# A change to a kernel

A Trainium2 kernel in raw Bass. Each change is traced through the code before it is run; then its result is given, and at the end why.

## The inputs

From the reference program:

~~~python
D_MODEL = 1024
BATCH = 1
SEQ = 256
DEPTH = 2
DEC_BATCH = 8
DEC_SEQ = 4
PAST_LEN = 256
PAGE_SIZE = 128
NSA_HEADS = 8
NSA_KV_HEADS = 2
NSA_GROUP = NSA_HEADS // NSA_KV_HEADS
HEAD_DIM = 64
NSA_WIDTH = NSA_HEADS * HEAD_DIM
KV_WIDTH = NSA_KV_HEADS * HEAD_DIM
CMP_BLOCK = 32
CMP_STRIDE = 16
CMP_HIDDEN = 128
SEL_BLOCK = 64
SEL_TOP_N = 16
SEL_FORCE = 1e4
WINDOW = 512
WIN_Q_BLOCK = 128
SEL_Q_BLOCK = 64
REL_BUCKETS = 32
REL_MAX_DIST = 128
M_HEADS = 4
M_HEAD_DIM = 128
M_WIDTH = M_HEADS * M_HEAD_DIM
CONV_W = 4
M_CHUNK = 64
D_FF = 2816
N_EXPERTS = 8
TOP_K = 2
MOE_BLOCK = 128
EPS = 1e-6
IN_WIDTHS = (NSA_WIDTH, KV_WIDTH, KV_WIDTH, KV_WIDTH, KV_WIDTH, KV_WIDTH, KV_WIDTH, 3 * NSA_HEADS, M_WIDTH, M_WIDTH, 2 * M_HEADS, D_MODEL, D_MODEL)
IN_COLS = NSA_WIDTH + 6 * KV_WIDTH + 3 * NSA_HEADS + 2 * M_WIDTH + 2 * M_HEADS + 2 * D_MODEL
kernel_name = 'nsa_mlstm_gated_hybrid_step'
~~~

The reference program's inputs, by name, type and shape:

~~~text
x_prompt: float32 [1, 256, 1024]
x_sample: float32 [8, 4, 1024]
cache_cmp_kv: float32 [2, 20, 128, 2, 2, 64]
cache_slc_kv: float32 [2, 20, 128, 2, 2, 64]
cache_win_kv: float32 [2, 8, 256, 2, 2, 64]
state_mlstm_C: float32 [2, 8, 4, 128, 128]
state_mlstm_n: float32 [2, 8, 4, 128]
state_mlstm_m: float32 [2, 8, 4]
state_mlstm_conv: float32 [2, 8, 3, 512]
page_table: int32 [8, 2]
rel_bias_table: float32 [32, 8]
norm_mix: float32 [2, 1024]
norm_ffn: float32 [2, 1024]
norm_final: float32 [1024]
w_in: float32 [2, 1024, 4384]
cmp_pe: float32 [2, 2, 32, 64]
cmp_w1: float32 [2, 2, 32, 64, 128]
cmp_w2: float32 [2, 2, 128, 64]
m_conv_w: float32 [2, 4, 512]
m_conv_b: float32 [2, 512]
m_qkv: float32 [2, 3, 4, 128, 128]
m_gate_bias: float32 [2, 2, 4]
m_norm: float32 [2, 512]
w_up_a: float32 [2, 512, 1024]
w_up_b: float32 [2, 512, 1024]
w_out: float32 [2, 1024, 1024]
ffn_w1: float32 [1, 1024, 2816]
ffn_w3: float32 [1, 1024, 2816]
ffn_w2: float32 [1, 2816, 1024]
moe_router: float32 [1, 1024, 8]
moe_w1: float32 [1, 8, 1024, 2816]
moe_w3: float32 [1, 8, 1024, 2816]
moe_w2: float32 [1, 8, 2816, 1024]
~~~

## The kernel

This version passes the check below. Parts that the changes do not touch are left out, as marked.

~~~python
from contextlib import ExitStack
import numpy as np
import concourse.bass as bass
from concourse import mybir
ALU = mybir.AluOpType
ACT = mybir.ActivationFunctionType
F32 = mybir.dt.float32
I32 = mybir.dt.int32
AX = mybir.AxisListType
P = 128
D = 1024
KD = D // P
T = 256
NB, TS = 8, 4
NS = NB * TS
N = T + NS
ROWS = (P, P, NS)
PAST = 256
H, KVH, HD = 8, 2, 64
G = H // KVH
MH, MD = 4, 128
EPS = 1e-6
NBUCKET, MAX_DIST = 32, 128
NC_BLK = 15
FF = 2816
NE = 8
NEG = -1e30
DIM0 = 259
WB = 544
OFF_KV = 512
OFF_G = OFF_KV + 768
OFF_U = OFF_G + 24
OFF_O = OFF_U + 512
OFF_IF = OFF_O + 512
OFF_GA = OFF_IF + 8
OFF_GB = OFF_GA + D
KV_HALF = 396
UE = T + 3 + NB * 7
NITEM = 12
MOE = 1
FCH = FF // 256
def constants():
    cols = {}
    parts = []
    def put(name, a):
        a = np.asarray(a, np.float32)
        full = np.zeros((P, a.shape[1]), np.float32)
        full[:a.shape[0]] = a
        cols[name] = (sum(p.shape[1] for p in parts), a.shape[1])
        parts.append(full)
    r = np.arange(P)
    put("ident", np.eye(P))
    put("rev", np.eye(P)[::-1])
    put("ones", np.ones((P, P)))
    put("causal", np.where(r[:, None] > r[None, :], -NEG, 0.0))
    q = np.arange(NS)
    same = q[:, None] // TS == q[None, :] // TS
    put("causal_s", np.where(same & (q[:, None] <= q[None, :]), 0.0, -NEG))
    put("headsel", np.repeat(np.eye(MH), P, axis=1))
    start = np.ones(N)
    first = np.concatenate([[0], T + TS * np.arange(NB)])
    start[first] = 0.0
    put("keep", np.tile(start, (MH, 1)))
    put("reset", np.tile(np.where(start == 0.0, NEG, 0.0), (MH, 1)))
    put("hrow", np.repeat(np.eye(H), 16, axis=0))
    put("cvalid", np.stack([r >= 31, np.ones(P)], axis=1))
    put("bsel", np.repeat(np.eye(NB), TS, axis=0))
    put("iota", np.tile(r, (P, 1)))
    put("tri", np.where(r[:, None] < r[None, :], 1.0, 0.0))
    e = np.arange(NE)
    put("elow", np.tile((e[None, :] < e[:, None]).astype(np.float32).reshape(1, 64), (P, 1)))
    put("etri", (e[:, None] < e[None, :]).astype(np.float32))
    put("valid", np.stack([np.ones(P), np.ones(P), r < NS], axis=1))
    put("item", np.tile(np.arange(NITEM), (NE, 1)))
    put("eidx", e[:, None])
    keep_cols = sum(p.shape[1] for p in parts)
    sel = np.zeros((H, TS, P))
    for row in range(P):
        sel[row % H, (row // H) % TS, row] = 1.0
    put("rowsel", sel.reshape(H, TS * P))
    dist = DIM0 - np.arange(WB)
    d = np.maximum(dist, 0)
    exact = NBUCKET // 2
    logp = exact + (np.log(np.maximum(d, 1).astype(np.float32) / exact)
                    / np.float32(np.log(MAX_DIST / exact)) * (NBUCKET - exact)).astype(np.int32)
    bucket = np.where(d < exact, d, np.minimum(logp, NBUCKET - 1))
    put("bucket", (bucket[None, :] == np.arange(NBUCKET)[:, None]).astype(np.float32))
    put("future", np.tile(np.where(dist < 0, NEG, 0.0), (H, 1)))
    own = np.zeros((P, 2, NS))
    for tile in range(2):
        for row in range(P):
            own[row, tile] = np.where(np.arange(NS) // TS == tile * 4 + row // 32, 0.0, NEG)
    put("own", own.reshape(P, 2 * NS))
    return np.ascontiguousarray(np.concatenate(parts, axis=1)), cols, keep_cols
CONST, CC, NKEEP = constants()
class Event:
    def __init__(self, sem, per, first=0, n=None):
        self.sem, self.per, self.first, self.n = sem, per, first, per if n is None else n
    def at(self, l, k=None):
        return l * self.per + self.first + (self.n if k is None else k)
    def steps(self, *counts):
        firsts = [sum(counts[:i]) for i in range(len(counts))]
        return [Event(self.sem, self.per, f, n) for f, n in zip(firsts, counts)]
def build(nc, a, outs):
    with ExitStack() as ctx:
        ctx.enter_context(nc.allow_non_contiguous_dma(reason="small state vectors"))
        NCOL = CONST.shape[1]
        SLOT = 6144
        MIX = 4160
        XN, YN = 4620, 4608
        TOT = 53100
        arena = ctx.enter_context(nc.sbuf_tensor("arena", [P, TOT], F32))
        pos = [0]
        def take(n, at=None):
            if at is None:
                at = pos[0]
                pos[0] += n
                assert pos[0] <= TOT, pos[0]
            return arena[:, at:at + n]
        cst = take(NKEEP)
        def c(name):
            o, n = CC[name]
            if o + n <= NKEEP:
                return cst[:, o:o + n]
            return cset[:, o - NKEEP:o - NKEEP + n]
# ... lines 126 to 128 left out
        gbias = take(4)
        biasP = take(H * T).rearrange("p (h x) -> p h x", h=H)
        biasC = take(2 * H * NC_BLK).rearrange("p (m h n) -> p m h n", m=2, h=H)
        biasS = take(2 * N).rearrange("p (m x) -> p m x", m=2)
        biasSc = take(NC_BLK)
        small = take(160)
        pti = ctx.enter_context(nc.sbuf_tensor("pages", [1, 16], I32))
        itemi = ctx.enter_context(nc.sbuf_tensor("items", [1, 16], I32))
        ring0 = pos[0]
        take(3 * SLOT)
        slot = [take(SLOT, ring0 + s * SLOT) for s in range(3)]
        gap = [ring0 + s * SLOT + MIX for s in range(3)]
        work0 = pos[0]
        qT_at = pos[0]
# ... lines 143 to 154 left out
        Y_at = pos[0]
# ... lines 156 to 168 left out
        PT = take(1024, B_at + 1024).rearrange("p (i r k x) -> p i r k x", i=2, r=2, k=2)
# ... lines 170 to 187 left out
        RT = take(3 * P).rearrange("p (m r) -> p m r", m=3)
        R = take(N)
# ... lines 190 to 210 left out
        tab = take(8, ring0 + 2 * SLOT + 2700)
        vrow = take(2 * P, ring0 + 2 * SLOT + 2720)
        xtok = take(3 * D, work0).rearrange("p (m c) -> p m c", m=3)
        Lh = take(H * 384, work0 + 3 * D).rearrange("p (h x) -> p h x", h=H)
        gT = take(22 * N, X_at).rearrange("p (f n) -> p f n", f=22)
        sil = take(2 * 2 * N, B_at).rearrange("p (i f n) -> p i f n", i=2, f=2)
        mpos = [work0]
        def mtake(n):
            mpos[0] += n
            assert mpos[0] <= Y_at
            return take(n, mpos[0] - n)
        h2 = mtake(3 * D).rearrange("p (m c) -> p m c", m=3)
        Xg = mtake(D).rearrange("p (k s) -> p k s", k=KD)
        yS = mtake(D)
        Sel = mtake(3 * P).rearrange("p (m s) -> p m s", m=3)
        SelG = mtake(3 * P).rearrange("p (m s) -> p m s", m=3)
        SelT = mtake(N)
        sl = mtake(512).rearrange("p (i x) -> p i x", i=2)
        gm = mtake(512).rearrange("p (i x) -> p i x", i=2)
        gTm = mtake(512).rearrange("p (i f x) -> p i f x", i=2, f=2)
        posT = mtake(N)
        gateT = mtake(N)
        gt = mtake(192).rearrange("p (m e j) -> p m e j", m=3, e=NE)
        eq = mtake(192).rearrange("p (m e j) -> p m e j", m=3, e=NE)
        lg, rank, sel, gate, gx, posm = (mtake(24).rearrange("p (m e) -> p m e", m=3) for _ in range(6))
        posI, gateI = (mtake(3 * NITEM).rearrange("p (m w) -> p m w", m=3) for _ in range(2))
# ... lines 237 to 257 left out
        ps = ctx.enter_context(nc.psum_tensor("ps", [P, 8, 512], F32))
        scr = nc.dram_tensor("bias_scratch", (H, WB), F32)
        gscr = nc.dram_tensor("gate_scratch", (2, NS, 24), F32)
        scr, gscr = scr.ap(), gscr.ap()
        def ev(name, per=1):
            return Event(ctx.enter_context(nc.semaphore(name)), per)
        wl = [ev(f"weights_in_{s}", 10) for s in range(3)]
# ... lines 265 to 314 left out
        st_kv, st_state = ev("st_kv", 16 * 12), ev("st_state", 16 * 8)
        st_win = ev("st_win", 16)
        ff_pe, ff_sil, ff_g = ev("ff_pe", 22), ev("ff_silu", 22), ev("ff_g", 22)
        fy_pe, fy_ev = ev("fy_pe", 8), ev("fy_ev", 8)
        lg_pe, pos_pe, nb_pe, tp_pe, it_pe = ev("route_tensor", 5).steps(1, 1, 1, 1, 1)
        lgx_d, sel_d, pos_d, nb_d, items = ev("route_vector", 5).steps(1, 1, 1, 1, 1)
        h2_ev, lgx_a, tp_ev = ev("route_scalar", 3).steps(1, 1, 1)
        g_sel, g_pe, g_ev, m_h, m_sil, m_g, m_t, m_gT, mo_pe, yS_ev, cmb_pe, cmb_ev = (ev(n) for n in (
            "m_select", "m_gather", "m_gather_ev", "m_hidden", "m_silu", "m_gated", "m_turned", "m_turned_ev", "m_out",
            "m_y_ev", "m_combine", "m_combined"))
        V_MIX, V_FFN, V_FIN, V_CW, V_CB, V_MN, V_PE = 0, 16, 32, 40, 72, 80, 88
        ident, ones, rev = c("ident"), c("ones"), c("rev")
        headsel = c("headsel").rearrange("p (h x) -> p h x", h=MH)
        hq = T // P
        def sview(t, h):
            return uext[:, h, T + 3:UE].rearrange("p (b x) -> p b x", b=NB)
        def pslot(s, k, n):
            return slot[s][:, 0:k * n].rearrange("p (k n) -> p k n", k=k)
        def loaded(s, u, l):
            return 48 * (u + 1) + (80 * (l + 1) if s == 0 else 0)
        def mixer_in(l, j):
            return loaded(j % 3, 10 * l + j // 3, l)
        block = ctx.enter_context(nc.Block())
        @block.sync
        def _(sp):
# ... lines 340 to 355 left out
            def put(s, pieces):
                for dst, src in pieces:
                    sp.dma_start(dst, src).then_inc(wl[s].sem, 16)
            def split(dst, src, cuts):
                return [(dst[:, i:j, :], src[:, i:j, :]) for i, j in zip(cuts[:-1], cuts[1:])]
            def mixer_chunk(l, j):
# ... lines 362 to 401 left out
            for l in range(2):
# ... lines 403 to 433 left out
                else:
                    sp.wait_ge(f_pe.sem, f_pe.at(1, 8))
                    sp.wait_ge(wo_pe.sem, wo_pe.at(1, 8))
                    sp.wait_ge(items.sem, items.at(0))
                    n_items = sp.value_load(itemi[0:1, NITEM:NITEM + 1], min_val=1, max_val=NITEM)
                    with sp.Fori(0, n_items) as w:
                        e = sp.value_load(itemi[0:1, bass.ds(w, 1)], min_val=0, max_val=NE - 1)
                        w1 = a["moe_w1"][0, e].rearrange("(k p) f -> p k f", p=P)
                        w3 = a["moe_w3"][0, e].rearrange("(k p) f -> p k f", p=P)
                        w2 = a["moe_w2"][0, e].rearrange("(f p) d -> p f d", p=P)
                        for ch in range(FCH):
                            sp.wait_ge(mo_pe.sem, FCH * w + (ch - 2 + FCH if ch >= 3 else (10, 11, 9)[ch]))
                            s = ch % 3
                            m = pslot(s, 16, 256)
                            put(s, [(m[:, 0:8, :], w1[:, :, 256 * ch:256 * ch + 256]),
                                    (m[:, 8:16, :], w3[:, :, 256 * ch:256 * ch + 256]),
                                    (slot[s][:, 4096:6144].rearrange("p (f d) -> p f d", f=2), w2[:, 2 * ch:2 * ch + 2, :])])
        @block.tensor
        def _(pe):
            def mm(out, lhsT, rhs, start=True, stop=True):
                return nc.tensor.matmul(out, lhsT, rhs, start=start, stop=stop)
            def tr(out, x):
                k = x.shape[0]
                return nc.tensor.transpose(out, x, ident[0:k, 0:k])
            def norm(idx):
                pe.wait_ge(sq_ev.sem, sq_ev.at(idx))
                for k in range(KD):
                    i = mm(ps[:, 0, 0:N], ones, hT[:, k, :], k == 0, k == KD - 1)
                i.then_inc(ss_pe0.sem, 1)
# ... lines 463 to 466 left out
            tr(ps[:, 2, 0:P], vrow[:, 0:P])
            tr(ps[:, 2, P:P + 24], vrow[0:24, P:2 * P]).then_inc(vt_pe0.sem, 1)
            pe.wait_ge(w8_ev.sem, w8_ev.at(0))
            rs = c("rowsel").rearrange("p (t r) -> p t r", t=TS)
# ... lines 471 to 496 left out
            for l in range(2):
# ... lines 498 to 507 left out
                pe.wait_ge(h_ev.sem, h_ev.at(2 * l))
                pe.wait_ge(wl[0].sem, mixer_in(l, 0))
                w = pslot(0, KD, 512)
                for g in range(G):
# ... lines 512 to 516 left out
                for f in range(2):
                    pe.wait_ge(wl[(1 + f) % 3].sem, mixer_in(l, 1 + f))
                    w = pslot(1 + f, KD, KV_HALF)
                    for m in range(3):
# ... lines 521 to 525 left out
                        i.then_inc(kv_pe.sem, 1)
                pe.wait_ge(wl[0].sem, mixer_in(l, 3))
                w = pslot(0, KD, 512)
                for h in range(MH):
# ... lines 530 to 535 left out
                    m.then_inc(u_pe.sem, 1)
                pe.wait_ge(wl[1].sem, mixer_in(l, 4))
                w = pslot(1, KD, 520)
                for h in range(MH):
# ... lines 540 to 555 left out
                m.then_inc(kt_pe.sem, 1)
                pe.wait_ge(wl[0].sem, mixer_in(l, 6))
                qkv = slot[0][:, 0:1536].rearrange("p (t h e) -> p t h e", t=3, h=MH)
                cw2 = slot[0][:, 1536:1664].rearrange("p (v d) -> p v d", v=2)
# ... lines 560 to 616 left out
                def scores(i):
                    q, h = i // H, i % H
                    v, g, ext = h // G, h % G, (q + 1) * P
                    if i >= 2:
                        pe.wait_ge(sa_ev.sem, sa_ev.at(l, i - 1))
                    for r in range(2):
                        m = mm(ps[:, 4 + i % 2, r * T:r * T + ext], qT[64 * v:64 * v + 64, g, q * P:q * P + P],
                               kTp[64 * v:64 * v + 64, r, 0:ext])
                    m.then_inc(s_pe.sem, 1)
                def turn(i):
                    q = i // H
                    pe.wait_ge(p_ev.sem, p_ev.at(l, i + 1))
                    if i >= 2:
                        pe.wait_ge(pt_ev.sem, pt_ev.at(l, i - 1))
                    for r in range(2):
                        for k in range(q + 1):
                            m = tr(ps[:, 6 + i % 2, (2 * r + k) * P:(2 * r + k + 1) * P], Pb[:, i % 2, r, k * P:k * P + P])
                    m.then_inc(t_pe.sem, 1)
# ... lines 635 to 724 left out
                def gates(h):
                    if h >= 1:
                        pe.wait_ge(md_ev.sem, md_ev.at(l, h))
                        pe.wait_ge(ma_ev.sem, ma_ev.at(l, h))
                    mm(ps[:, 6, 0:N], headsel[0:MH, h, :], Mrow[0:MH, :])
                    mm(ps[:, 7, 0:T], mkT[:, h, 0:P], mqT[:, h, 0:T])
                    mm(ps[:, 7, T:T + P], mkT[:, h, P:T], mqT[:, h, P:T])
                    mm(ps[0:NS, 7, 384:416], mkT[:, h, T:N], mqT[:, h, T:N]).then_inc(mb_pe.sem, 1)
# ... lines 733 to 773 left out
                m.then_inc(no_pe.sem, 1)
                pe.wait_ge(wl[1].sem, mixer_in(l, 7))
                pe.wait_ge(om_ev.sem, om_ev.at(l))
                pe.wait_ge(son_ev.sem, son_ev.at(l))
                pe.wait_ge(no_ev.sem, no_ev.at(l))
                for d in range(8):
                    ju, jg = (7, 10)[d // 4], (8, 9, 11, 12)[d // 2]
                    pe.wait_ge(wl[ju % 3].sem, mixer_in(l, ju))
                    pe.wait_ge(wl[jg % 3].sem, mixer_in(l, jg))
                    up = pslot(ju % 3, 8, 512)[:, :, (d % 4) * P:(d % 4) * P + P]
                    wg = pslot(jg % 3, 16, 256)[:, :, (d % 2) * P:(d % 2) * P + P]
# ... lines 785 to 796 left out
                for d in range(8):
                    pe.wait_ge(wl[(13 + d // 4) % 3].sem, mixer_in(l, 13 + d // 4))
                    w = pslot((13 + d // 4) % 3, KD, 512)
                    if d >= 4:
# ... lines 801 to 804 left out
                if l == 0:
                    norm(1)
                    pe.wait_ge(h_ev.sem, h_ev.at(1))
                    for f in range(22):
                        if f % 2 == 0:
                            pe.wait_ge(wl[(f // 2) % 3].sem, loaded((f // 2) % 3, 5 + f // 6, 0))
                        w = pslot((f // 2) % 3, 16, 256)[:, :, (f % 2) * P:(f % 2) * P + P]
                        b = 1 + 2 * (f % 3)
# ... lines 813 to 819 left out
                    for d in range(8):
                        ch = FCH + d // 2
                        if d % 2 == 0:
                            pe.wait_ge(wl[ch % 3].sem, loaded(ch % 3, 5 + ch // 3, 0))
                        w = pslot(ch % 3, 22, 256)[:, :, (d % 2) * P:(d % 2) * P + P]
                        if d >= 4:
# ... lines 826 to 829 left out
                elif MOE:
# ... lines 831 to 849 left out
                    mm(ps[0:NE, 1, 100:101], c("etri")[0:NE, :], nblk[0:NE, :]).then_inc(nb_pe.sem, 1)
                    pe.wait_ge(h2_ev.sem, h2_ev.at(0))
                    for m in range(3):
                        n = ROWS[m]
# ... lines 854 to 860 left out
                        mm(ps[0:n, 4, 16 * m:16 * m + NITEM], posT[0:NE, m * P:m * P + n], Mw[0:NE, :], True, False)
                        mm(ps[0:n, 4, 16 * m:16 * m + NITEM], ones[0:NE, 0:n], off[0:NE, :], False, True)
                        mm(ps[0:n, 4, 64 + 16 * m:64 + 16 * m + NITEM], gateT[0:NE, m * P:m * P + n], Mw[0:NE, :])
                    mm(ps[0:1, 4, 128:128 + NITEM], c("eidx")[0:NE, :], Mw[0:NE, :])
                    mm(ps[0:1, 4, 128 + NITEM:129 + NITEM], nblk[0:NE, :], ones[0:NE, 0:1]).then_inc(it_pe.sem, 1)
                    pe.wait_ge(items.sem, items.at(0))
                    pe.sem_inc(mo_pe.sem, FCH)
                    n_items = pe.value_load(itemi[0:1, NITEM:NITEM + 1], min_val=1, max_val=NITEM)
                    with pe.Fori(0, n_items) as w:
                        pe.wait_ge(g_sel.sem, w + 1)
                        pe.wait_ge(cmb_ev.sem, 8 * w + 8)
                        for k in range(KD):
                            for m in range(3):
                                n = ROWS[m]
                                mm(ps[:, k // 4, (k % 4) * P:(k % 4) * P + P], h2[0:n, m, k * P:k * P + P], Sel[0:n, m, :],
                                   m == 0, m == 2)
                        for m in range(3):
                            n = ROWS[m]
                            i = tr(ps[:, 5, m * P:m * P + n], SelG[0:n, m, :])
                        i.then_inc(g_pe.sem, 1)
                        pe.wait_ge(g_ev.sem, w + 1)
                        def out_products(ch):
                            w2 = slot[ch % 3][:, 4096:6144].rearrange("p (f d) -> p f d", f=2)
                            pe.wait_ge(m_gT.sem, FCH * w + ch + 1)
                            for f in range(2):
                                for x in range(2):
                                    i = mm(ps[:, 6 + x, :], gTm[:, ch % 2, f, :], w2[:, f, 512 * x:512 * x + 512],
                                           ch == 0 and f == 0, ch == FCH - 1 and f == 1)
                            i.then_inc(mo_pe.sem, 1)
                        for ch in range(FCH):
                            s = ch % 3
                            before = 48 * 15 + (160 if s == 0 else 0)
                            pe.wait_ge(wl[s].sem, w * (48 * (4, 4, 3)[s]) + before + 48 * (ch // 3 + 1))
                            m = pslot(s, 16, 256)
                            if ch >= 2:
                                pe.wait_ge(m_g.sem, FCH * w + ch - 1)
                            for x in range(2):
                                for k in range(KD):
                                    i = mm(ps[:, 2 + ch % 2, 256 * x:256 * x + 256], Xg[:, k, :], m[:, 8 * x + k, :],
                                           k == 0, k == KD - 1)
                            i.then_inc(m_h.sem, 1)
                            if ch >= 1:
                                out_products(ch - 1)
                            pe.wait_ge(m_g.sem, FCH * w + ch + 1)
                            for f in range(2):
                                i = tr(ps[:, 4 + ch % 2, f * P:f * P + P], gm[:, ch % 2, f * P:f * P + P])
                            i.then_inc(m_t.sem, 1)
                        out_products(FCH - 1)
                        pe.wait_ge(yS_ev.sem, w + 1)
                        for d in range(KD):
                            if d >= 4:
                                pe.wait_ge(cmb_ev.sem, 8 * w + 8 + d - 3)
                            mm(ps[:, d % 4, 0:N], yS[:, d * P:d * P + P], SelT[:, :]).then_inc(cmb_pe.sem, 1)
                    pe.wait_ge(cmb_ev.sem, 8 * n_items + 8)
            norm(3 + MOE)
            pe.wait_ge(h_ev.sem, h_ev.at(3 + MOE))
# ... lines 917 to 922 left out
        def _(act):
            def fn(out, x, f, **kw):
                return nc.scalar.activation(out, x, f, **kw)
            def copy(out, x, scale=1.0):
                return nc.scalar.activation(out, x, ACT.Copy, scale=scale)
            def norm(idx):
                act.wait_ge(x_done.sem, x_done.at(idx))
                fn(hT[:, :, :], xT[:, :, :], ACT.Square).then_inc(sq_ev.sem, 1)
                act.wait_ge(var_ev.sem, var_ev.at(idx))
                fn(srow, srow, ACT.Sqrt).then_inc(sd_ev.sem, 1)
# ... lines 933 to 937 left out
            for l in range(2):
# ... lines 939 to 1053 left out
                if l == 0:
                    norm(1)
                    act.wait_ge(st_state.sem, st_state.at(0))
                    for f in range(22):
                        act.wait_ge(ff_pe.sem, ff_pe.at(0, f + 1))
                        if f >= 2:
                            act.wait_ge(ff_g.sem, ff_g.at(0, f - 1))
                        fn(sil[:, f % 2, 0, :], ps[:, 1 + 2 * (f % 3), 0:N], ACT.Silu).then_inc(ff_sil.sem, 1)
                elif MOE:
                    norm(3)
                    act.wait_ge(lg_pe.sem, lg_pe.at(0))
                    act.wait_ge(st_kv.sem, st_kv.at(1))
                    for m in range(3):
                        n = ROWS[m]
                        i = copy(h2[0:n, m, :].rearrange("p (b x) -> p b x", b=2), ps[0:n, 2 + 2 * m:4 + 2 * m, :])
                    i.then_inc(h2_ev.sem, 1)
                    act.wait_ge(lgx_d.sem, lgx_d.at(0))
                    fn(gx[:, :, :], gx[:, :, :], ACT.Exp).then_inc(lgx_a.sem, 1)
                    act.wait_ge(tp_pe.sem, tp_pe.at(0))
                    copy(posT[0:NE, :], ps[0:NE, 2, 0:N])
                    copy(gateT[0:NE, :], ps[0:NE, 3, 0:N]).then_inc(tp_ev.sem, 1)
                    act.wait_ge(items.sem, items.at(0))
                    n_items = act.value_load(itemi[0:1, NITEM:NITEM + 1], min_val=1, max_val=NITEM)
                    with act.Fori(0, n_items) as w:
                        act.wait_ge(g_pe.sem, w + 1)
                        copy(Xg[:, :, :].rearrange("p (b k) s -> p b (k s)", b=2), ps[:, 0:2, :])
                        copy(SelT[:, :], ps[:, 5, 0:N]).then_inc(g_ev.sem, 1)
                        for ch in range(FCH):
                            act.wait_ge(m_h.sem, FCH * w + ch + 1)
                            if ch >= 2:
                                act.wait_ge(m_g.sem, FCH * w + ch - 1)
                            fn(sl[:, ch % 2, :], ps[:, 2 + ch % 2, 0:256], ACT.Silu).then_inc(m_sil.sem, 1)
                            act.wait_ge(m_t.sem, FCH * w + ch + 1)
                            if ch >= 2:
                                act.wait_ge(mo_pe.sem, FCH * w + FCH + ch - 1)
                            copy(gTm[:, ch % 2, :, :], ps[:, 4 + ch % 2, 0:256].rearrange("p (f x) -> p f x", f=2)
                                 ).then_inc(m_gT.sem, 1)
                        act.wait_ge(mo_pe.sem, FCH * w + 2 * FCH)
                        copy(yS[:, :].rearrange("p (b x) -> p b x", b=2), ps[:, 6:8, :]).then_inc(yS_ev.sem, 1)
            norm(3 + MOE)
            act.wait_ge(y_pe.sem, y_pe.at(0))
            for m in range(3):
                n = ROWS[m]
                e = copy(ytok[0:n, m, :].rearrange("p (b x) -> p b x", b=2), ps[0:n, 1 + 2 * m:3 + 2 * m, :])
            e.then_inc(y_ev.sem, 1)
        @block.vector
        def _(dve):
            V = nc.vector
            def tt(out, x, y, op):
                return V.tensor_tensor(out, x, y, op)
            def bc(x, n):
                return bass.AP(x.tensor, x.offset, list(x.ap[:-1]) + [[0, n]]) if x.ap[-1][1] == 1 else x
            def rep(x, n):
                return bass.AP(x.tensor, x.offset, list(x.ap) + [[0, n]])
            def norm(idx, col):
                dve.wait_ge(ss_pe0.sem, ss_pe0.at(idx))
                V.tensor_scalar(srow, ps[:, 0, 0:N], 1.0 / D, EPS, ALU.mult, ALU.add).then_inc(var_ev.sem, 1)
                dve.wait_ge(sd_ev.sem, sd_ev.at(idx))
                V.reciprocal(srow, srow)
                dve.drain()
                for k in range(KD):
                    i = V.scalar_tensor_tensor(out=hT[:, k, :], in0=xT[:, k, :], scalar=vT[:, col + k:col + k + 1],
                                               in1=srow, op0=ALU.mult, op1=ALU.mult)
                i.then_inc(h_ev.sem, 1)
            def x_is_done():
                dve.drain()
                dve.sem_inc(x_done.sem, 1)
# ... lines 1121 to 1142 left out
            for l in range(2):
# ... lines 1144 to 1242 left out
                def scale(i):
                    q, h = i // H, i % H
                    g = gg[:, i % 2, :]
                    x = Pb[:, i % 2, :, 0:(q + 1) * P]
                    dve.wait_ge(ex_ev.sem, ex_ev.at(l, i + 1))
                    V.reciprocal(g, sums[:, i % 2, :])
                    dve.drain()
                    tt(g, g, gns[:, q, 3 * h + 1:3 * h + 3], ALU.mult)
                    dve.drain()
                    tt(x, x, rep(g, (q + 1) * P), ALU.mult).then_inc(p_ev.sem, 1)
# ... lines 1253 to 1310 left out
                tt(r[8][:, T:N].rearrange("p (b t) -> p b t", b=NB), r[3][:, T:N].rearrange("p (b t) -> p b t", b=NB),
                   rep(last, TS), ALU.subtract).then_inc(row_d.sem, 1)
                dve.wait_ge(rt_ev.sem, rt_ev.at(l))
                for m in range(3):
# ... lines 1315 to 1395 left out
                if l == 0:
                    norm(1, V_FFN)
                    dve.wait_ge(st_state.sem, st_state.at(0))
                    for f in range(22):
                        dve.wait_ge(ff_sil.sem, ff_sil.at(0, f + 1))
# ... lines 1401 to 1405 left out
                elif MOE:
                    norm(3, V_FFN + 8)
                    dve.wait_ge(st_state.sem, st_state.at(1))
                    dve.wait_ge(st_kv.sem, st_kv.at(1))
                    def mid(x, n):
                        return bass.AP(x.tensor, x.offset, [x.ap[0], x.ap[1], [0, n], x.ap[2]])
                    V.memset(lg[:, :, :], 0.0)
                    dve.drain()
                    dve.wait_ge(lg_pe.sem, lg_pe.at(0))
                    V.tensor_copy(lg[:, 0:2, :], ps[:, 1, 0:16].rearrange("p (m e) -> p m e", m=2))
                    V.tensor_copy(lg[0:NS, 2, :], ps[0:NS, 1, 16:24])
                    dve.drain()
                    low = c("elow").rearrange("p (e j) -> p e j", e=NE)
# ... lines 1419 to 1422 left out
                    for m in range(3):
                        tt(eq[:, m, :, :], eq[:, m, :, :], low, ALU.mult)
                    tt(gx[:, :, :], lg[:, :, :], rep(gmx, NE), ALU.subtract).then_inc(lgx_d.sem, 1)
                    dve.drain()
                    tt(gt[:, :, :, :], gt[:, :, :, :], eq[:, :, :, :], ALU.add)
# ... lines 1428 to 1472 left out
                    for m in range(3):
                        n = ROWS[m]
                        V.tensor_copy(posI[0:n, m, :], ps[0:n, 4, 16 * m:16 * m + NITEM])
                        V.tensor_copy(gateI[0:n, m, :], ps[0:n, 4, 64 + 16 * m:64 + 16 * m + NITEM])
                    V.tensor_copy(itemi[0:1, 0:NITEM + 1], ps[0:1, 4, 128:129 + NITEM]).then_inc(items.sem, 1)
                    dve.drain()
                    dve.sem_inc(cmb_ev.sem, 8)
                    dve.wait_ge(items.sem, items.at(0))
                    n_items = dve.value_load(itemi[0:1, NITEM:NITEM + 1], min_val=1, max_val=NITEM)
                    with dve.Fori(0, n_items) as w:
                        for m in range(3):
                            n = ROWS[m]
                            V.tensor_scalar(Sel[0:n, m, :], c("iota")[0:n, :], posI[0:n, m, bass.ds(w, 1)], None, ALU.is_equal)
                            i = V.tensor_scalar(SelG[0:n, m, :], c("iota")[0:n, :], posI[0:n, m, bass.ds(w, 1)],
                                                gateI[0:n, m, bass.ds(w, 1)], ALU.is_equal, ALU.mult)
                        i.then_inc(g_sel.sem, 1)
                        for ch in range(FCH):
                            dve.wait_ge(m_sil.sem, FCH * w + ch + 1)
                            if ch >= 2:
                                dve.wait_ge(m_t.sem, FCH * w + ch - 1)
                            tt(gm[:, ch % 2, :], sl[:, ch % 2, :], ps[:, 2 + ch % 2, 256:512], ALU.mult).then_inc(m_g.sem, 1)
                        for d in range(KD):
                            dve.wait_ge(cmb_pe.sem, 8 * w + d + 1)
                            tt(xT[:, d, :], xT[:, d, :], ps[:, d % 4, 0:N], ALU.add).then_inc(cmb_ev.sem, 1)
                        dve.drain()
                    x_is_done()
            norm(3 + MOE, V_FIN)
        @block.gpsimd
        def _(pool):
            pool.dma_start(pti[:, :], a["pages"]).then_inc(pt_in.sem, 16)
            pool.wait_ge(pt_in.sem, 16)
            cmpQ = cmpN.rearrange("p s (u q d) -> p s u q d", u=4, q=2)
            def pairs(x):
                return x.rearrange("(r q) (u d) -> r q u d", q=2, u=4)
            def page(l, cache, b, g):
                v = pool.value_load(pti[0:1, 2 * b + g:2 * b + g + 1], min_val=0, max_val=a[cache].shape[1] - 1)
                return a[cache][l, v]
            for l in range(2):
                if l == 1:
                    pool.wait_ge(st_state.sem, st_state.at(0))
                    pool.wait_ge(fy_pe.sem, fy_pe.at(0))
                pool.dma_start(cvp[0:24, :], a["state_conv"][l].rearrange("b j c -> (b j) c")).then_inc(cvp_in.sem, 16)
# ... lines 1515 to 1572 left out
                def own_values(h):
                    if h >= 1:
                        pool.wait_ge(cn_pe.sem, cn_pe.at(l, h))
                    y, z = mv[0:NS, 2, h, :], c("bsel")[0:NS, :]
                    nc.gpsimd.tensor_tensor(mvz[0:NS, :, :], bass.AP(y.tensor, y.offset, [y.ap[0], [0, NB], y.ap[1]]),
                                            bass.AP(z.tensor, z.offset, [z.ap[0], z.ap[1], [0, 129]]), ALU.mult
                                            ).then_inc(vz_ev.sem, 1)
# ... lines 1580 to 1588 left out
                pool.wait_ge(cp_ev.sem, cp_ev.at(l))
                pool.dma_start(outs["p_C"][l, 0].rearrange("h d e -> d h e"), Cp[:, :, 0:MD]).then_inc(st_state.sem, 16)
                pool.wait_ge(cn_ev.sem, cn_ev.at(l))
                pool.dma_start(outs["s_C"][l].rearrange("b h d e -> d (b h) e"),
                               C0[:, :, :, 0:MD].rearrange("p b h e -> p (b h) e")).then_inc(st_state.sem, 16)
                pool.dma_start(outs["p_m"][l].rearrange("b h -> h b"), mout[0:MH, 0:1]).then_inc(st_state.sem, 16)
                pool.dma_start(outs["s_m"][l].rearrange("b h -> h b"), mout[0:MH, 1:9]).then_inc(st_state.sem, 16)
                pool.wait_ge(no_ev.sem, no_ev.at(l))
                pool.dma_start(outs["s_n"][l].rearrange("b h d -> (b h) d"), nout[0:NS, 0:P]).then_inc(st_state.sem, 16)
                pool.dma_start(outs["p_n"][l, 0], nout[0:MH, P:2 * P]).then_inc(st_state.sem, 16)
                pool.dma_start(outs["p_conv"][l, 0], cvo[0:3, :]).then_inc(st_state.sem, 16)
                pool.dma_start(outs["s_conv"][l].rearrange("b j c -> (b j) c"), cvo[3:27, :]).then_inc(st_state.sem, 16)
            pool.wait_ge(y_ev.sem, y_ev.at(0))
            pool.dma_start(outs["y_p"][0].rearrange("(m p) c -> p m c", p=P), ytok[:, 0:2, :]).then_inc(y_st.sem, 16)
# ... lines 1603 to 1607 left out
OUTS = [("y_p", (1, T, D)), ("y_s", (NB, TS, D)),
# ... lines 1609 to 1612 left out
RETURN_SHAPES = [(1, T, D), (NB, TS, D), (2, 1, T, 2, 2, 64), (2, 1, T, 2, 2, 64), (2, 1, T, 2, 2, 64),
# ... lines 1614 to 1616 left out
def kernel(**inputs):
# ... lines 1618 to 1636 left out
    for name, v in arrays.items():
        v = np.ascontiguousarray(v)
        feeds["in_" + name] = v
        a[name] = nc.dram_tensor("in_" + name, v.shape, mybir.dt.from_np(v.dtype), kind="ExternalInput").ap()
    outs = {n: nc.dram_tensor("out_" + n, s, F32, kind="ExternalOutput").ap() for n, s in OUTS}
# ... lines 1642 to 1645 left out
~~~

## The check

Each version is built for the chip and then run in the instruction-level simulator with its race detector on. The run must end, and the outputs must be finite and agree with the reference within bounds. A version can fail by a data race, a semaphore race, a deadlock, NaN or inf, wrong values, a read of memory that it has not written, or a refusal by the build. The simulator fills memory that was never written with NaN and refuses most reads of bytes that still belong to an earlier tile.

## Change 1, to the kernel above

~~~diff
--- before.py
+++ after.py
@@ -6,6 +6,7 @@
 ACT = mybir.ActivationFunctionType
 F32 = mybir.dt.float32
 I32 = mybir.dt.int32
+F32R = mybir.dt.float32r
 AX = mybir.AxisListType
 P = 128
 D = 1024
@@ -38,6 +39,8 @@
 UE = T + 3 + NB * 7
 NITEM = 12
 MOE = 1
+NRAW = 6
+NU = 33
 FCH = FF // 256
 def constants():
     cols = {}
@@ -93,6 +96,8 @@
     put("own", own.reshape(P, 2 * NS))
     return np.ascontiguousarray(np.concatenate(parts, axis=1)), cols, keep_cols
 CONST, CC, NKEEP = constants()
+UNITS = [("A", 0), ("B", 0)] + [u for c in range(1, FCH) for u in (("A", c), ("B", c), ("C", c - 1))] + [("C", FCH - 1)]
+UNIT_AT = {u: i for i, u in enumerate(UNITS)}
 class Event:
     def __init__(self, sem, per, first=0, n=None):
         self.sem, self.per, self.first, self.n = sem, per, first, per if n is None else n
@@ -108,8 +113,9 @@
         SLOT = 6144
         MIX = 4160
         XN, YN = 4620, 4608
-        TOT = 53100
-        arena = ctx.enter_context(nc.sbuf_tensor("arena", [P, TOT], F32))
+        TOT = 53104
+        BASE = 16640
+        arena = nc.alloc_sbuf_tensor_at("arena", [P, TOT], F32, offset=BASE)
         pos = [0]
         def take(n, at=None):
             if at is None:
@@ -132,8 +138,8 @@
         biasS = take(2 * N).rearrange("p (m x) -> p m x", m=2)
         biasSc = take(NC_BLK)
         small = take(160)
-        pti = ctx.enter_context(nc.sbuf_tensor("pages", [1, 16], I32))
-        itemi = ctx.enter_context(nc.sbuf_tensor("items", [1, 16], I32))
+        pti = nc.alloc_sbuf_tensor_at("pages", [1, 16], I32, offset=BASE + 4 * TOT)
+        itemi = nc.alloc_sbuf_tensor_at("items", [1, 16], I32, offset=BASE + 4 * TOT + 64)
         ring0 = pos[0]
         take(3 * SLOT)
         slot = [take(SLOT, ring0 + s * SLOT) for s in range(3)]
@@ -214,20 +220,30 @@
         Lh = take(H * 384, work0 + 3 * D).rearrange("p (h x) -> p h x", h=H)
         gT = take(22 * N, X_at).rearrange("p (f n) -> p f n", f=22)
         sil = take(2 * 2 * N, B_at).rearrange("p (i f n) -> p i f n", i=2, f=2)
-        mpos = [work0]
+        raw = [take(2048, ring0 + i * 2048) for i in range(NRAW)]
+        SPLIT_AT = ring0 + NRAW * 2048
+        NSPLIT = 6 * 2048 + 6 * D + 3 * P + 2 * D + 1024
+        spl = nc.alloc_sbuf_tensor_at("split", [P, NSPLIT], F32R, offset=BASE + 4 * SPLIT_AT)
+        spos = [0]
+        def stake(n):
+            spos[0] += n
+            return spl[:, spos[0] - n:spos[0]]
+        Wh = [stake(2048).rearrange("p (k n) -> p k n", k=4) for _ in range(3)]
+        Wl = [stake(2048).rearrange("p (k n) -> p k n", k=4) for _ in range(3)]
+        h2h, h2l = (stake(3 * D).rearrange("p (m c) -> p m c", m=3) for _ in range(2))
+        Sel = stake(3 * P).rearrange("p (m s) -> p m s", m=3)
+        Xh, Xl = (stake(D).rearrange("p (k s) -> p k s", k=KD) for _ in range(2))
+        gTh, gTl = (stake(512).rearrange("p (i f x) -> p i f x", i=2, f=2) for _ in range(2))
+        mpos = [SPLIT_AT + NSPLIT]
         def mtake(n):
             mpos[0] += n
-            assert mpos[0] <= Y_at
+            assert mpos[0] <= pos[0]
             return take(n, mpos[0] - n)
-        h2 = mtake(3 * D).rearrange("p (m c) -> p m c", m=3)
-        Xg = mtake(D).rearrange("p (k s) -> p k s", k=KD)
         yS = mtake(D)
-        Sel = mtake(3 * P).rearrange("p (m s) -> p m s", m=3)
         SelG = mtake(3 * P).rearrange("p (m s) -> p m s", m=3)
         SelT = mtake(N)
         sl = mtake(512).rearrange("p (i x) -> p i x", i=2)
         gm = mtake(512).rearrange("p (i x) -> p i x", i=2)
-        gTm = mtake(512).rearrange("p (i f x) -> p i f x", i=2, f=2)
         posT = mtake(N)
         gateT = mtake(N)
         gt = mtake(192).rearrange("p (m e j) -> p m e j", m=3, e=NE)
@@ -319,9 +335,11 @@
         lg_pe, pos_pe, nb_pe, tp_pe, it_pe = ev("route_tensor", 5).steps(1, 1, 1, 1, 1)
         lgx_d, sel_d, pos_d, nb_d, items = ev("route_vector", 5).steps(1, 1, 1, 1, 1)
         h2_ev, lgx_a, tp_ev = ev("route_scalar", 3).steps(1, 1, 1)
-        g_sel, g_pe, g_ev, m_h, m_sil, m_g, m_t, m_gT, mo_pe, yS_ev, cmb_pe, cmb_ev = (ev(n) for n in (
-            "m_select", "m_gather", "m_gather_ev", "m_hidden", "m_silu", "m_gated", "m_turned", "m_turned_ev", "m_out",
-            "m_y_ev", "m_combine", "m_combined"))
+        h2l_ev = ev("route_low")
+        raw_in = [ev(f"unit_in_{i}") for i in range(NRAW)]
+        g_sel, g_pe, g_ev, hi, lo, used, m_sil, m_g, m_t, m_gh, m_gl, yS_ev, cmb_pe, cmb_ev = (ev(n) for n in (
+            "m_select", "m_gather", "m_gather_ev", "unit_high", "unit_low", "unit_used", "m_silu", "m_gated", "m_turned",
+            "m_turned_high", "m_turned_low", "m_y_ev", "m_combine", "m_combined"))
         V_MIX, V_FFN, V_FIN, V_CW, V_CB, V_MN, V_PE = 0, 16, 32, 40, 72, 80, 88
         ident, ones, rev = c("ident"), c("ones"), c("rev")
         headsel = c("headsel").rearrange("p (h x) -> p h x", h=MH)
@@ -441,13 +459,20 @@
                         w1 = a["moe_w1"][0, e].rearrange("(k p) f -> p k f", p=P)
                         w3 = a["moe_w3"][0, e].rearrange("(k p) f -> p k f", p=P)
                         w2 = a["moe_w2"][0, e].rearrange("(f p) d -> p f d", p=P)
-                        for ch in range(FCH):
-                            sp.wait_ge(mo_pe.sem, FCH * w + (ch - 2 + FCH if ch >= 3 else (10, 11, 9)[ch]))
-                            s = ch % 3
-                            m = pslot(s, 16, 256)
-                            put(s, [(m[:, 0:8, :], w1[:, :, 256 * ch:256 * ch + 256]),
-                                    (m[:, 8:16, :], w3[:, :, 256 * ch:256 * ch + 256]),
-                                    (slot[s][:, 4096:6144].rearrange("p (f d) -> p f d", f=2), w2[:, 2 * ch:2 * ch + 2, :])])
+                        for i, (kind, ch) in enumerate(UNITS):
+                            s = i % NRAW
+                            before = i - NRAW if i >= NRAW else (30 + s if s < 3 else 24 + s) - NU
+                            sp.wait_ge(lo.sem, NU * w + NU + before + 1)
+                            if kind == "C":
+                                m = raw[s].rearrange("p (f d) -> p f d", f=2)
+                                for f in range(2):
+                                    sp.dma_start(m[:, f, :], w2[:, 2 * ch + f, :]).then_inc(raw_in[s].sem, 16)
+                            else:
+                                k0 = 0 if kind == "A" else 4
+                                m = raw[s].rearrange("p (k x n) -> p k x n", k=4, x=2)
+                                cc = slice(256 * ch, 256 * ch + 256)
+                                sp.dma_start(m[:, :, 0, :], w1[:, k0:k0 + 4, cc]).then_inc(raw_in[s].sem, 16)
+                                sp.dma_start(m[:, :, 1, :], w3[:, k0:k0 + 4, cc]).then_inc(raw_in[s].sem, 16)
         @block.tensor
         def _(pe):
             def mm(out, lhsT, rhs, start=True, stop=True):
@@ -864,48 +889,48 @@
                     mm(ps[0:1, 4, 128:128 + NITEM], c("eidx")[0:NE, :], Mw[0:NE, :])
                     mm(ps[0:1, 4, 128 + NITEM:129 + NITEM], nblk[0:NE, :], ones[0:NE, 0:1]).then_inc(it_pe.sem, 1)
                     pe.wait_ge(items.sem, items.at(0))
-                    pe.sem_inc(mo_pe.sem, FCH)
+                    pe.sem_inc(used.sem, NU)
+                    pe.wait_ge(h2l_ev.sem, 1)
                     n_items = pe.value_load(itemi[0:1, NITEM:NITEM + 1], min_val=1, max_val=NITEM)
                     with pe.Fori(0, n_items) as w:
                         pe.wait_ge(g_sel.sem, w + 1)
                         pe.wait_ge(cmb_ev.sem, 8 * w + 8)
-                        for k in range(KD):
-                            for m in range(3):
-                                n = ROWS[m]
-                                mm(ps[:, k // 4, (k % 4) * P:(k % 4) * P + P], h2[0:n, m, k * P:k * P + P], Sel[0:n, m, :],
-                                   m == 0, m == 2)
+                        for x, part in enumerate((h2h, h2l)):
+                            for k in range(KD):
+                                for m in range(3):
+                                    n = ROWS[m]
+                                    mm(ps[:, 2 * x + k // 4, (k % 4) * P:(k % 4) * P + P], part[0:n, m, k * P:k * P + P],
+                                       Sel[0:n, m, :], m == 0, m == 2)
                         for m in range(3):
                             n = ROWS[m]
                             i = tr(ps[:, 5, m * P:m * P + n], SelG[0:n, m, :])
                         i.then_inc(g_pe.sem, 1)
                         pe.wait_ge(g_ev.sem, w + 1)
-                        def out_products(ch):
-                            w2 = slot[ch % 3][:, 4096:6144].rearrange("p (f d) -> p f d", f=2)
-                            pe.wait_ge(m_gT.sem, FCH * w + ch + 1)
-                            for f in range(2):
-                                for x in range(2):
-                                    i = mm(ps[:, 6 + x, :], gTm[:, ch % 2, f, :], w2[:, f, 512 * x:512 * x + 512],
-                                           ch == 0 and f == 0, ch == FCH - 1 and f == 1)
-                            i.then_inc(mo_pe.sem, 1)
-                        for ch in range(FCH):
-                            s = ch % 3
-                            before = 48 * 15 + (160 if s == 0 else 0)
-                            pe.wait_ge(wl[s].sem, w * (48 * (4, 4, 3)[s]) + before + 48 * (ch // 3 + 1))
-                            m = pslot(s, 16, 256)
-                            if ch >= 2:
+                        for i, (kind, ch) in enumerate(UNITS):
+                            if kind == "A" and ch >= 2:
                                 pe.wait_ge(m_g.sem, FCH * w + ch - 1)
-                            for x in range(2):
-                                for k in range(KD):
-                                    i = mm(ps[:, 2 + ch % 2, 256 * x:256 * x + 256], Xg[:, k, :], m[:, 8 * x + k, :],
-                                           k == 0, k == KD - 1)
-                            i.then_inc(m_h.sem, 1)
-                            if ch >= 1:
-                                out_products(ch - 1)
-                            pe.wait_ge(m_g.sem, FCH * w + ch + 1)
-                            for f in range(2):
-                                i = tr(ps[:, 4 + ch % 2, f * P:f * P + P], gm[:, ch % 2, f * P:f * P + P])
-                            i.then_inc(m_t.sem, 1)
-                        out_products(FCH - 1)
+                            if kind == "C":
+                                pe.wait_ge(m_gl.sem, FCH * w + ch + 1)
+                            pe.wait_ge(lo.sem, NU * w + NU + i + 1)
+                            wh, wlo = Wh[i % 3], Wl[i % 3]
+                            for j in range(4):
+                                if kind == "C":
+                                    o, xh, xl = ps[:, 6 + j % 2, :], gTh[:, ch % 2, j // 2, :], gTl[:, ch % 2, j // 2, :]
+                                    first, last = ch == 0 and j < 2, ch == FCH - 1 and j >= 2
+                                else:
+                                    k = j + (4 if kind == "B" else 0)
+                                    o, xh, xl = ps[:, 2 + ch % 2, :], Xh[:, k, :], Xl[:, k, :]
+                                    first, last = k == 0, k == KD - 1
+                                mm(o, xh, wh[:, j, :], first, False)
+                                mm(o, xh, wlo[:, j, :], False, False)
+                                m = mm(o, xl, wh[:, j, :], False, last)
+                            m.then_inc(used.sem, 1)
+                            if kind == "C" and ch < FCH - 1 or (kind, ch) == ("B", 0):
+                                c = ch + 1 if kind == "C" else 0
+                                pe.wait_ge(m_g.sem, FCH * w + c + 1)
+                                for f in range(2):
+                                    m = tr(ps[:, 4 + c % 2, f * P:f * P + P], gm[:, c % 2, f * P:f * P + P])
+                                m.then_inc(m_t.sem, 1)
                         pe.wait_ge(yS_ev.sem, w + 1)
                         for d in range(KD):
                             if d >= 4:
@@ -1063,9 +1088,10 @@
                     norm(3)
                     act.wait_ge(lg_pe.sem, lg_pe.at(0))
                     act.wait_ge(st_kv.sem, st_kv.at(1))
+                    act.wait_ge(st_state.sem, st_state.at(1))
                     for m in range(3):
                         n = ROWS[m]
-                        i = copy(h2[0:n, m, :].rearrange("p (b x) -> p b x", b=2), ps[0:n, 2 + 2 * m:4 + 2 * m, :])
+                        i = copy(h2h[0:n, m, :].rearrange("p (b x) -> p b x", b=2), ps[0:n, 2 + 2 * m:4 + 2 * m, :])
                     i.then_inc(h2_ev.sem, 1)
                     act.wait_ge(lgx_d.sem, lgx_d.at(0))
                     fn(gx[:, :, :], gx[:, :, :], ACT.Exp).then_inc(lgx_a.sem, 1)
@@ -1075,20 +1101,37 @@
                     act.wait_ge(items.sem, items.at(0))
                     n_items = act.value_load(itemi[0:1, NITEM:NITEM + 1], min_val=1, max_val=NITEM)
                     with act.Fori(0, n_items) as w:
+                        def high(i):
+                            s = i % NRAW
+                            uses = 6 if s < 3 else 5
+                            act.wait_ge(raw_in[s].sem, w * (32 * uses) + 32 * (i // NRAW + 1))
+                            act.wait_ge(used.sem, NU * w + NU + i - 2)
+                            copy(Wh[i % 3], raw[s].rearrange("p (k n) -> p k n", k=4)).then_inc(hi.sem, 1)
+                        high(0)
+                        high(1)
                         act.wait_ge(g_pe.sem, w + 1)
-                        copy(Xg[:, :, :].rearrange("p (b k) s -> p b (k s)", b=2), ps[:, 0:2, :])
+                        for x, part in enumerate((Xh, Xl)):
+                            copy(part.rearrange("p (b k) s -> p b (k s)", b=2), ps[:, 2 * x:2 * x + 2, :])
                         copy(SelT[:, :], ps[:, 5, 0:N]).then_inc(g_ev.sem, 1)
+                        high(2)
                         for ch in range(FCH):
-                            act.wait_ge(m_h.sem, FCH * w + ch + 1)
+                            b = UNIT_AT["B", ch]
+                            act.wait_ge(used.sem, NU * w + NU + b + 1)
                             if ch >= 2:
                                 act.wait_ge(m_g.sem, FCH * w + ch - 1)
                             fn(sl[:, ch % 2, :], ps[:, 2 + ch % 2, 0:256], ACT.Silu).then_inc(m_sil.sem, 1)
+                            if ch < FCH - 1:
+                                high(b + (2 if ch == 0 else 3))
                             act.wait_ge(m_t.sem, FCH * w + ch + 1)
-                            if ch >= 2:
-                                act.wait_ge(mo_pe.sem, FCH * w + FCH + ch - 1)
-                            copy(gTm[:, ch % 2, :, :], ps[:, 4 + ch % 2, 0:256].rearrange("p (f x) -> p f x", f=2)
-                                 ).then_inc(m_gT.sem, 1)
-                        act.wait_ge(mo_pe.sem, FCH * w + 2 * FCH)
+                            copy(gTh[:, ch % 2, :, :], ps[:, 4 + ch % 2, 0:256].rearrange("p (f x) -> p f x", f=2)
+                                 ).then_inc(m_gh.sem, 1)
+                            if ch < FCH - 1:
+                                high(UNIT_AT["C", ch])
+                                if ch < FCH - 2:
+                                    high(UNIT_AT["A", ch + 2])
+                                else:
+                                    high(NU - 1)
+                        act.wait_ge(used.sem, NU * w + 2 * NU)
                         copy(yS[:, :].rearrange("p (b x) -> p b x", b=2), ps[:, 6:8, :]).then_inc(yS_ev.sem, 1)
             norm(3 + MOE)
             act.wait_ge(y_pe.sem, y_pe.at(0))
@@ -1409,6 +1452,12 @@
                     dve.wait_ge(st_kv.sem, st_kv.at(1))
                     def mid(x, n):
                         return bass.AP(x.tensor, x.offset, [x.ap[0], x.ap[1], [0, n], x.ap[2]])
+                    dve.wait_ge(h2_ev.sem, 1)
+                    for m in range(3):
+                        n = ROWS[m]
+                        i = tt(h2l[0:n, m, :].rearrange("p (b x) -> p b x", b=2), ps[0:n, 2 + 2 * m:4 + 2 * m, :],
+                               h2h[0:n, m, :].bitcast(F32).rearrange("p (b x) -> p b x", b=2), ALU.subtract)
+                    i.then_inc(h2l_ev.sem, 1)
                     V.memset(lg[:, :, :], 0.0)
                     dve.drain()
                     dve.wait_ge(lg_pe.sem, lg_pe.at(0))
@@ -1477,6 +1526,7 @@
                     V.tensor_copy(itemi[0:1, 0:NITEM + 1], ps[0:1, 4, 128:129 + NITEM]).then_inc(items.sem, 1)
                     dve.drain()
                     dve.sem_inc(cmb_ev.sem, 8)
+                    dve.sem_inc(lo.sem, NU)
                     dve.wait_ge(items.sem, items.at(0))
                     n_items = dve.value_load(itemi[0:1, NITEM:NITEM + 1], min_val=1, max_val=NITEM)
                     with dve.Fori(0, n_items) as w:
@@ -1486,11 +1536,26 @@
                             i = V.tensor_scalar(SelG[0:n, m, :], c("iota")[0:n, :], posI[0:n, m, bass.ds(w, 1)],
                                                 gateI[0:n, m, bass.ds(w, 1)], ALU.is_equal, ALU.mult)
                         i.then_inc(g_sel.sem, 1)
+                        def low(i):
+                            dve.wait_ge(hi.sem, NU * w + i + 1)
+                            tt(Wl[i % 3], raw[i % NRAW].rearrange("p (k n) -> p k n", k=4), Wh[i % 3].bitcast(F32),
+                               ALU.subtract).then_inc(lo.sem, 1)
+                        for i in range(3):
+                            low(i)
                         for ch in range(FCH):
+                            b = UNIT_AT["B", ch]
                             dve.wait_ge(m_sil.sem, FCH * w + ch + 1)
                             if ch >= 2:
                                 dve.wait_ge(m_t.sem, FCH * w + ch - 1)
                             tt(gm[:, ch % 2, :], sl[:, ch % 2, :], ps[:, 2 + ch % 2, 256:512], ALU.mult).then_inc(m_g.sem, 1)
+                            if ch < FCH - 1:
+                                low(b + (2 if ch == 0 else 3))
+                            dve.wait_ge(m_gh.sem, FCH * w + ch + 1)
+                            tt(gTl[:, ch % 2, :, :], ps[:, 4 + ch % 2, 0:256].rearrange("p (f x) -> p f x", f=2),
+                               gTh[:, ch % 2, :, :].bitcast(F32), ALU.subtract).then_inc(m_gl.sem, 1)
+                            if ch < FCH - 1:
+                                low(UNIT_AT["C", ch])
+                                low(UNIT_AT["A", ch + 2] if ch < FCH - 2 else NU - 1)
                         for d in range(KD):
                             dve.wait_ge(cmb_pe.sem, 8 * w + d + 1)
                             tt(xT[:, d, :], xT[:, d, :], ps[:, d % 4, 0:N], ALU.add).then_inc(cmb_ev.sem, 1)
~~~

### Trace

1. The diff, in its order.
   - Constants: `F32R`, `NRAW=6`, `NU=33`, and the `UNITS`/`UNIT_AT` tables.
   - `arena`, `pti` and `itemi` move to fixed addresses.
   - `raw` has six buffers of 2048 words. An F32R tensor `split` overlays the arena. The `mtake` buffers move behind it.
   - Semaphores `h2l_ev`, `raw_in[0..5]`, `hi`, `lo`, `used`, `m_gh` and `m_gl` come in; `m_h`, `m_gT` and `mo_pe` go.
   - SP loads 33 units per item.
   - PE gathers high and low parts into banks 0-3, hidden products go to banks 2/3, outputs to banks 6/7, transposes to banks 4/5.
   - ACT rounds the high parts and gains a `st_state` wait.
   - DVE subtracts to form the low parts `h2l`, `Wl` and `gTl`.

2. Unit table. The count is 2 + 10·3 + 1 = 33 = `NU`. A(c)=3c-1 for c≥1, B(c)=3c for c≥1 with B(0)=1, C(c)=3c+4 up to C(9)=31, and C(10)=32. ACT calls `high` on 0, 1, 2; then at ch=0 on 3, 4, 5; at ch=1 on 6, 7, 8; at ch=9 on 30, 31, 32. DVE calls `low` in the same order. Every unit occurs once and in order, so counting on `hi` and `lo` matches the unit indices.

3. Space in bytes. The arena ends at 16640 + 4·53104 = 229056. `pages` takes 64 bytes to 229120 and `items` 64 to 229184. The active partition is 224 KiB = 229376, so it fits. Whether a hidden allocation shares this space is not printed.

4. Overlay. `raw` covers ring0 to ring0+12288, which is slots 0 and 1. `split` needs 6·2048+6·1024+384+2048+1024 = 21888 words, equal to the takes. `Wh` is exactly slot 2, `Wl` is work0 to +6144, `h2h` and `h2l` reach +12288, and the rest reaches +15744. The printed `mtake` buffers add 1024+384+288+1024+576+384+144+72 = 3896 words, plus hidden ones. The new assertion allows them beyond `Y_at`. Do they overwrite live data? The last mixer reads of layer 1 precede `x_done`, which `norm(3)` waits for. Output stores are covered by `st_kv.at(1)` and `st_state.at(1)`, and ACT gained the second wait before writing `h2h`. The hidden takes decide whether anything persistent lies there; the printed waits cover the visible users.

5. Slot reuse on entry. SP waits on `wo_pe.at(1, 8)` and then on `lo`, which DVE raises only after routing. PE has left slots 0-2 by then. ACT's first `Wh` write needs `raw_in[0] >= 32`, so it follows too.

6. SP thresholds. For w=0, s=0: before = 30-33 = -3, wait 31. For s=5: before = 29-33 = -4, wait 30. The initial `lo` of 33 meets both. For i=6 the wait is 34, which is `low(0)`. For w=1, s=0 the wait is 33+33-2 = 64, which is `low(30)` of item 0, the last user of slot 0. Slot 3's last unit is 27: wait 66-6+1 = 61, matching.

7. DMA counts. Each unit posts two DMAs of 16. Slots 0-2 have 6 uses and slots 3-5 have 5, as `uses` says. Could two units share a partial count? The next load waits for `low` of the old unit, which waited for `high`, which waited for the full 32. Only one unit is in flight per semaphore, as the Trainium skill's DMA page asks.

8. Split buffers. `high(i)` waits `used >= NU*w+NU+i-2`, which is unit i-3 finished. That unit had waited for its `lo`, so DVE's read of `Wh[i % 3]` is over as well. `low(i)` follows `hi`, so PE has also left `Wl[i % 3]`. At w=1, i=0 the value is 64, unit 30. This closes for both writers.

9. Deadlock trial. PE does units 0 and 1; DVE gates chunk 0; PE transposes 0; ACT copies `gTh` and does `high(4)` needing unit 1 and `high(5)` needing unit 2, whose `lo` was given in the opening three. DVE does `low(3)`, `gTl`, `low(4)`, `low(5)`. ACT at ch=1 needs unit 3, ready; `high(6)` needs unit 3; `m_t` 2 needs C0 with `m_gl` 1 and `m_g` 2, both available from DVE, which reaches gating after `low(5)`. At ch=8 DVE supplies unit 29. At ch=9 `high(32)` needs unit 29 done, and A10 needs `m_g` 9, already given. At ch=10 ACT needs unit 30, and transpose 10 follows C9. C10 needs `m_gl` 11. The chain drains.

10. PSUM. The low gather takes banks 2/3; for w=0 their `h2` contents are read under `h2_ev` and `h2l_ev`, and for w>0 `cmb_ev` covers the combine. A0 and A1 overwrite them after `g_ev`. A(c) waits for `m_g` of c-2. Transpose c comes after C(c-1), which waited for `m_gl` c, so banks 4/5 are read out. DVE's `gTl` read follows ACT's copy by `m_gh`. Banks 6/7 are rewritten after `yS_ev` of the previous item. No two engines meet in one bank. Could PE's routing writes hit banks 2-7 while DVE forms `h2l`? The routing transposes into 2 and 3 come after the `nb` product, which uses DVE results made after `h2l`. Some PE lines between are hidden.

11. Remaining hazards. `gTh[ch % 2]` is rewritten after `m_t` ch, which follows C(ch-1) in PE order and hence C(ch-2), and follows `gTl` of ch-1. `gm` waits for `m_t`, `sl` for `m_g`. `Sel` is rewritten after all combines. These close.

12. Shapes and values. `raw` as (k x n) makes each `[:, j, :]` w1 then w3, 512 wide, one bank. For C, j gives f=j//2 and column half j%2, matching bank 6+j%2. The start flag falls once per bank: k=0 for hidden, ch=0 with j<2 for output. Three products drop only low times low. `Xh` and `Xl` are one-hot gathers of already rounded values, so they lose nothing.

13. Operands. Both sides of every split product are F32R, written by ACT or DVE as F32R; subtraction reads them through `bitcast(F32)`. Each DVE subtraction has at most one PSUM input, and SBUF inputs start at partition 0. The Trainium skill gives no width limit for float32r that 128 or 512 columns break.

14. Semaphore ordering. `used` is raised only by PE, `lo` only by DVE, `hi` only by ACT. The opening increments of 33 come before the loops, and all three counts only rise.

15. Weighing. No printed fault was found. The riskiest new access is `high(i)` overwriting `Wh[i % 3]`; `act.wait_ge(used.sem, NU * w + NU + i - 2)` closes it. Residual risk lies in the hidden placement behind `Y_at` and in how the builder accepts overlaid F32R storage. A pass is forecast.

Verdict before the run: it passes the check (chance of passing: 77 in 100).

### Result

The version was refused by the build.

~~~text
AssertionError: SBUF tensor split_52 offset=104980 not aligned to 32
  line 1707, in kernel: build(nc, a, outs)
  line 226, in build: spl = nc.alloc_sbuf_tensor_at("split", [P, NSPLIT], F32R, offset=BASE + 4 * SPLIT_AT)
~~~

## Trying a fix

The message says that `split` starts at byte 104980, which is no multiple of 32. The allocation asks for `BASE + 4 * SPLIT_AT`. Since 104980 - 16640 = 88340, `SPLIT_AT` is word 22085, and `ring0` is 22085 - 12288 = 9797. `BASE` is 520·32 and the raw buffers fill whole 32-byte units, so the remainder comes from `ring0`: 9797 mod 8 = 5. The new `spl` line set it off. A repair must round `ring0` up by three words before the ring is taken; moving `SPLIT_AT` alone would break the match of `Wh` with slot 2. `pages` and `items`, at 229056 and 229120, are aligned. The build stopped before another slip of the change: `c = ch + 1 if kind == "C" else 0` makes `c` local to the tensor function, so `c("rowsel")` there would fail. That name needs changing too.

~~~diff
--- before.py
+++ after.py
@@ -141,4 +141,5 @@
         pti = nc.alloc_sbuf_tensor_at("pages", [1, 16], I32, offset=BASE + 4 * TOT)
         itemi = nc.alloc_sbuf_tensor_at("items", [1, 16], I32, offset=BASE + 4 * TOT + 64)
+        take(-pos[0] % 8)
         ring0 = pos[0]
         take(3 * SLOT)
@@ -927,8 +928,8 @@
                             m.then_inc(used.sem, 1)
                             if kind == "C" and ch < FCH - 1 or (kind, ch) == ("B", 0):
-                                c = ch + 1 if kind == "C" else 0
-                                pe.wait_ge(m_g.sem, FCH * w + c + 1)
+                                turned = ch + 1 if kind == "C" else 0
+                                pe.wait_ge(m_g.sem, FCH * w + turned + 1)
                                 for f in range(2):
-                                    m = tr(ps[:, 4 + c % 2, f * P:f * P + P], gm[:, c % 2, f * P:f * P + P])
+                                    m = tr(ps[:, 4 + turned % 2, f * P:f * P + P], gm[:, turned % 2, f * P:f * P + P])
                                 m.then_inc(m_t.sem, 1)
                         pe.wait_ge(yS_ev.sem, w + 1)
~~~

The three words move `ring0` to 9800 and `SPLIT_AT` to 22088, so `split` starts at byte 104992 = 3281·32. The takes fitted 53100 words before the change, so they should now end by 53103, inside `TOT` of 53104. Renaming the integer leaves `c` the constant lookup. Later buffers shift together if hidden placements are relative. The remaining risk is a fault the build stop hid: live data under the `mtake` buffers, or the overlaid F32R tensor. Chance of passing: 77 in 100.

The patched version was refused by the build.

~~~text
DOES NOT COMPILE: (TensorTensor: I-6839)Source Kernel "kernel:"File "kernel.py",line 1147 [INTERNAL_ERROR] [NCC_IBIR228] State buffer allocation failed: total size of tensors that need to be allocated in state buffer to execute I-6839 exceeds state buffer per-partition capacity.
Total accessed bytes per partition: 299976
Tensor details:
arena_49: 212416 Bytes per Partition and total of: 27189248 Bytes in SB
split_52: 87552 Bytes per Partition and total of: 11206656 Bytes in SB
split_52: 87552 Bytes per Partition and total of: 11206656 Bytes in SB
SB partition size: 229376
[cut]
~~~

### A second try, on top of the first

The first fault is gone: the build passes the alignment and the tensor function, and a limit they hid now shows. The cut message refuses TensorTensor I-6839, whose accessed tensors count 299976 bytes per partition against 229376. It lists `arena_49` with 212416 = 4·53104 and `split_52` twice with 87552 = 4·21888; one of each makes 299968, and the other 8 bytes are not named. The back end thus counts whole tensors, though their bytes overlay. The instruction is likely `tt` in `low`, which reads `raw` in the arena and `Wh` and writes `Wl`. The `spl` allocation set it off. Beside the arena 16960 bytes remain. One allocation per `stake` makes `Wh[i]` and `Wl[i]` 8192 bytes each: 212416 + 16384 = 228800. The same place also cures `high` and the `Sel` comparison, which join arena and `split` too.

~~~diff
--- before.py
+++ after.py
@@ -225,9 +225,11 @@
         SPLIT_AT = ring0 + NRAW * 2048
         NSPLIT = 6 * 2048 + 6 * D + 3 * P + 2 * D + 1024
-        spl = nc.alloc_sbuf_tensor_at("split", [P, NSPLIT], F32R, offset=BASE + 4 * SPLIT_AT)
         spos = [0]
         def stake(n):
+            at = spos[0]
             spos[0] += n
-            return spl[:, spos[0] - n:spos[0]]
+            assert spos[0] <= NSPLIT
+            part = nc.alloc_sbuf_tensor_at(f"split_at_{at}", [P, n], F32R, offset=BASE + 4 * (SPLIT_AT + at))
+            return part[:, 0:n]
         Wh = [stake(2048).rearrange("p (k n) -> p k n", k=4) for _ in range(3)]
         Wl = [stake(2048).rearrange("p (k n) -> p k n", k=4) for _ in range(3)]
~~~

Every piece keeps its address, and all sizes are multiples of eight words, so the 32-byte rule holds. The largest printed sum, in `low`, becomes 228800, or 228808 with the unnamed 8, under 229376; other split operations need less. The margin is only 568 bytes. The new risks are how the build treats twelve more overlaid tensors, and a run-time fault in the hidden placements that no run has reached yet. Chance of passing: 77 in 100.

The patched version passed the check.

The run confirms that the padding, the rename and the division of `split` pass together, though no hunk was tested alone and nothing was run on a chip. The patch cures the faults for the check. It gives up three words and no overlap. "A repair must round `ring0` up" is too strict: rounding `SPLIT_AT` alone up by three words would also meet the alignment rule, and the printed expert loop does not need `Wh` to match slot 2. That variant was not run.

## Why change 1 failed

The first message gives the first rule: a tensor placed with `alloc_sbuf_tensor_at` as here, with only an offset given, must start at a multiple of 32 bytes. Before the change, `sbuf_tensor` chose the placements, and the split data did not exist. The arena's slices, packed by `take` without padding, need no such alignment.

The second message gives another rule: the tensors that one instruction accesses, each counted once at its whole size, must together fit the 229376 bytes of an SBUF partition. Overlaid addresses do not reduce that total. Before the change an operation between two slices of the arena counted the arena alone, which fits. A second large tensor over the same bytes broke this wherever one instruction used both.

Python's rule for `c` is separate: a name assigned anywhere in a function body is local to the whole of it. Before the change, the tensor function had no such assignment and `c` reached the constant lookup.

On a chip. The build refuses this version, so no program exists and nothing reaches a chip.

The trace in hindsight. Step 3 checked only the upper end: "it fits". It never took `BASE + 4 * SPLIT_AT` modulo 32. The odd takes, such as `take(NC_BLK)` with 15 words, showed that `ring0` need not be a multiple of 8. The printed takes before the ring, `NKEEP` = 1994 included, sum to 5037, which is 5 modulo 8. `ring0` was 9797, so the left-out takes add 4760 words, a multiple of 8. That part could not be read from the printed lines.

Step 4 counted 21888 words for `split` but only as space laid over the arena. It did not ask what one instruction reaching both tensors is charged. Step 13 asked about engine operands and not about the allocation. Step 15 did name the risk of "how the builder accepts overlaid F32R storage", which is where the second refusal lay, but gave it no arithmetic.

No step visited Python scope, and this one was fully printed: the assignment to `c` in the tensor function and the earlier `rs = c("rowsel")`. The resulting UnboundLocalError was not run, because the alignment stopped the build first and the first patch already renamed the variable. It contradicts "No printed fault was found", and the patched version does not have it. The unit and semaphore counts in steps 2 and 6 to 8 recount correctly.

To carry over. When a change places tensors at hand-computed SBUF offsets, reduce each start modulo 32 bytes as well as checking the end. Where such tensors overlay each other, also add up the whole sizes of the distinct tensors that one instruction touches and compare the sum with the partition. When the change adds a local name inside an engine's function, check that the name does not shadow a helper used elsewhere in that function.
